# A change to a kernel

A Trainium2 kernel in Tile for eight cores. Each change is traced through the code before it is run; then its result is given, and at the end why.

## The inputs

From the reference program:

~~~python
D_MODEL = 2048
BATCH = 1
SEQ = 256
DEPTH = 2
N_A_LAYERS = DEPTH // 2
N_B_LAYERS = DEPTH - N_A_LAYERS
EPS = 1e-6
SSM_EXPAND = 2
D_INNER = SSM_EXPAND * D_MODEL
SSM_HEAD_DIM = 64
SSM_HEADS = D_INNER // SSM_HEAD_DIM
SSM_GROUPS = 8
SSM_HEADS_PER_GROUP = SSM_HEADS // SSM_GROUPS
D_STATE = 128
CONV_WIDTH = 4
SSD_CHUNK = 128
D_BC = SSM_GROUPS * D_STATE
D_XBC = D_INNER + 2 * D_BC
D_IN_PROJ = D_INNER + D_XBC + SSM_HEADS
ATT_HEAD_DIM = 128
ATT_HEADS = D_MODEL // ATT_HEAD_DIM
D_ATT = ATT_HEADS * ATT_HEAD_DIM
Q_BLOCK = 128
FFN_MULT_OF = 256
D_FF = -(-8 * D_MODEL // (3 * FFN_MULT_OF)) * FFN_MULT_OF
kernel_name = 'yoco_mamba2_fox_hybrid'
~~~

The reference program's inputs, by name, type and shape, before any split over the cores:

~~~text
x: bfloat16 [1, 256, 2048]
a_norm_w: bfloat16 [1, 2048]
a_in_proj: bfloat16 [1, 2048, 10304]
a_conv_w: bfloat16 [1, 4, 6144]
a_conv_b: bfloat16 [1, 6144]
a_dt_bias: bfloat16 [1, 64]
a_A_log: bfloat16 [1, 64]
a_D: bfloat16 [1, 64]
a_gnorm_w: bfloat16 [1, 4096]
a_out_proj: bfloat16 [1, 4096, 2048]
kv_norm_w: bfloat16 [2048]
w_kvf: bfloat16 [2048, 4112]
b_f: bfloat16 [16]
k_norm_w: bfloat16 [128]
b_norm_w: bfloat16 [1, 2048]
w_q: bfloat16 [1, 2048, 2048]
q_norm_w: bfloat16 [1, 128]
w_o: bfloat16 [1, 2048, 2048]
ffn_norm_w: bfloat16 [2, 2048]
w_gate_up: bfloat16 [2, 2048, 11264]
w_down: bfloat16 [2, 5632, 2048]
~~~

## The kernel

This version passes the check below. Parts that the changes do not touch are left out, as marked.

~~~python
import concourse.bass as bass
import concourse.tile as tile
from concourse import mybir
F32 = mybir.dt.float32
F16 = mybir.dt.float16
BF = mybir.dt.bfloat16
ACT = mybir.ActivationFunctionType
ALU = mybir.AluOpType
AX = mybir.AxisListType
G8 = [list(range(8))]
EPS = 1e-6
NSLOT = 13
# ... lines 13 to 18 stand in the diff
        "a_out_proj": (None, c, None),
        "w_down": (None, c, None),
        "w_q": (None, None, c),
        "w_o": (None, c, None),
    }
def kernel(tc, ins, outs):
    nc = tc.nc
    V, S, T, Pq, SP = nc.vector, nc.scalar, nc.tensor, nc.gpsimd, nc.sync
    from contextlib import ExitStack
    with ExitStack() as es:
        es.enter_context(tc.manual_schedule())
        pool = lambda n, b, **k: es.enter_context(tc.tile_pool(name=n, bufs=b, **k))
        cst = pool("cst", 1)
        wp = pool("wp", NSLOT)
        tmp = pool("tmp", 1)
        psb = pool("psb", 1, space=bass.MemoryType.PSUM)
        share = {}
        for h in range(2):
            for n, g in (("xt", "A"), ("snd", "A"), ("xT", "B"), ("gg", "C"), ("y", "C"), ("lgs", "C"), ("sz", "D"), ("t1_", "D"),
                         ("dec", "E"), ("jk", "E"), ("t2_", "E"), ("xa", "F"), ("act", "F"), ("xn", "G"), ("gb", "G"), ("yn", "H"), ("qk", "H"),
                         ("yT", "I"), ("pT", "I"), ("xdt", "J"), ("pn", "J"), ("gt", "L"), ("yo", "L"), ("zt", "L"), ("xk", "N"), ("u5", "N"), ("gs", "M"), ("et", "M"), ("xw", "M")):
                share[f"{n}{h}"] = f"{g}{h}"
        def tt(shape, dt, name):
            return tmp.tile(shape, dt, name=name, tag=share.get(name, name))
        bank_order = [7, 1, 3, 0, 2, 5, 4, 6]
        nbank = [0]
        def acc(dt=F32, b=None):
            if b is None:
                b = bank_order[nbank[0] % 8]
                nbank[0] += 1
            return psb.tile([128, 512], dt, name="acc", tag=f"b{b}")
        big = acc
        mm = lambda out, l, r, st, sp: T.matmul(out, lhsT=l, rhs=r, start=st, stop=sp, skip_group_check=True)
        S.preload_act_table_set("natural_log_exp_and_others")
        vec = cst.tile([16, 128], BF, name="vec")
        vecb = cst.tile([42, 128], BF, name="vecb")
        cw = cst.tile([5, 768], BF, name="cw")
# ... lines 56 to 58 left out
        S.dma_start(out=vec[:], in_=r2(ins["a_norm_w"][0, :]))
# ... lines 60 to 66 left out
        I32 = cst.tile([128, 128], F32, name="I32")
# ... lines 68 to 70 left out
        ps = nc.sync.partition_id()
# ... lines 72 to 79 left out
        for lo, n, src in ((0, 8, ins["a_dt_bias"][0:1, bass.ds(pp * 8, 8)]), (8, 8, ins["a_A_log"][0:1, bass.ds(pp * 8, 8)])):
            Pq.dma_start(out=rowv[:, lo:lo + n], in_=src)
        Pq.dma_start(out=rowv[:, 16:18], in_=ins["b_f"][bass.ds(pp * 2, 2)].unsqueeze(0))
        def late_loads():
# ... lines 84 to 94 left out
            Pq.dma_start(out=vecb[24:40, :], in_=r2(ins["b_norm_w"][0, :]))
            Pq.dma_start(out=vecb[40:41, :], in_=r2(ins["k_norm_w"][:]))
            Pq.dma_start(out=vecb[41:42, :], in_=r2(ins["q_norm_w"][0, :]))
        kp = lambda ap: ap.rearrange("(k p) c -> p k c", p=128)
        wdmas = []
        def wdma(out, in_, throttle=AHEAD):
            n = 2
            for d in out.shape:
                n *= d
            i = SP.dma_start(out=out, in_=in_).ins
            if throttle:
                left = throttle - n
                for name, m in reversed(wdmas):
                    left -= m
                    if left < 0:
                        tc.add_manual_dep(i, name, mybir.DependencyInfo(mybir.DependencyClass.Sync, mybir.DependencyReason.DATA), reason="queue depth")
                        break
            wdmas.append((i.name, n))
        def wtile():
            return wp.tile([128, WSLOT], BF, name="w", tag="w")
        def load_cols(src, col, n=256, throttle=AHEAD, parts=None):
            t = wtile()[:, 0:16 * n].rearrange("p (k c) -> p k c", k=16)
            for i in range(4):
                for lo, sz, c in (parts or ((0, n, col),)):
                    wdma(t[:, 4 * i:4 * i + 4, lo:lo + sz], kp(src[i * 512:(i + 1) * 512, bass.ds(c, sz)]), throttle)
            return [t[:, i, :] for i in range(16)]
        ip = ins["a_in_proj"][0]
        wdtt = cst.tile([128, 16, 8], BF, name="wdt")
        wfb = cst.tile([128, 16, 2], BF, name="wfb")
        wbc = load_cols(ip, 0, 256, False, ((0, 128, ps * 128 + 8192), (128, 128, ps * 128 + 9216)))
        wdma(wdtt[:], kp(ip[:, bass.ds(ps * 8 + 10240, 8)]), False)
        wxs = [load_cols(ip, ps * 512 + 4096 + i * 256, 256, False) for i in range(2)]
        wz = [load_cols(ip, ps * 512 + i * 256, 256, False) for i in range(2)]
        def load_rows(src, nfull, last, throttle=AHEAD):
            res = []
            n = nfull + (1 if last else 0)
            for g in range((n + 1) // 2):
# ... lines 132 to 148 stand in the diff
                for g in range(6):
                    n = 3 if g < 5 else 1
                    if p == 0:
                        ts.append(wtile()[:].rearrange("p (k c) -> p k c", k=3))
# ... lines 153 to 163 stand in the diff
        T.transpose(q[:, 0:16], vec[:], Ibf[0:16, 0:16])
        V.tensor_copy(anw[:], q[:, 0:16])
        def rsq(out, ss, n):
            w = out.shape[1]
            t = tt([128, 4], F32, name="rsqt")
            Pq.tensor_scalar(out=t[:, 0:w], in0=ss, scalar1=1.0 / n, scalar2=EPS, op0=ALU.mult, op1=ALU.add)
            Pq.tensor_tensor(out=out, in0=t[:, 0:w], in1=mhalf[:, 0:w], op=ALU.pow)
        def softplus_tail(x, w, nm):
            t = tt([128, 8], F32, name="sp_" + nm)
            V.scalar_tensor_tensor(out=t[:, 0:w], in0=x, scalar=-1.0, in1=x, op0=ALU.mult, op1=ALU.max)
            S.activation(t[:, 0:w], t[:, 0:w], ACT.Exp, scale=-1.0)
            S.activation(t[:, 0:w], t[:, 0:w], ACT.Ln, bias=1.0)
            return t[:, 0:w]
        def bcast_rows(rst, nm, half=None, b=None):
            q = acc(F32, b)
            mm(q[:, 0:128], rst.to_broadcast([128, 128]), I32[:], True, True)
# ... lines 180 to 183 left out
            t2 = tt([128, 128], F16, name="rh_" + nm)
            S.copy(t2[:], q[:, 0:128])
            return t, t2
        rcvA = [cst.tile([128, 8, 256], F16, name=f"rcvA{h}") for h in range(2)]
        rcvG = [cst.tile([128, 8 * 129], F32, name=f"rcvG{h}") for h in range(2)]
# ... lines 189 to 196 stand in the diff
            return bk, lambda m: bk[m // 4][:, (m % 4) * 128:(m % 4 + 1) * 128]
# ... lines 198 to 205 stand in the diff
        class Send:
            def __init__(self, h, scale=1.0):
                self.h, self.scale = h, scale
                self.snd = tt([128, 16, 128], F16, name=f"snd{h}")
            def evict(self, i, bank, eng):
                d = self.snd[:, 4 * i:4 * i + 4, :].rearrange("p a b -> p (a b)")
                if eng is S:
                    S.activation(d, bank[:], ACT.Copy, scale=self.scale)
                else:
                    V.tensor_scalar(out=d, in0=bank[:], scalar1=self.scale, scalar2=None, op0=ALU.mult)
            def go(self):
                s, dst = next(semi), rcvA[self.h][:]
                inc = cc.remote_dma_broadcast_einops(dst, self.snd[:].rearrange("p (s b) c -> p s (b c)", s=8), remote_sem=s, rearrange="R p S f -> S p R f")
                cc.wait_inc(s, inc, acquire=[dst])
        def send(bk, h, scale=1.0):
            x = Send(h, scale)
            for i in range(4):
                x.evict(i, bk[i], (V, S)[i % 2])
            x.go()
        def reduce(h):
            r = rcvA[h]
            t1 = tt([128, 4, 256], F16, name=f"t1_{h}")
            t2 = tt([128, 2, 256], F32, name=f"t2_{h}")
            V.tensor_tensor(out=t1[:], in0=r[:, 0:4, :], in1=r[:, 4:8, :], op=ALU.add)
            V.tensor_tensor(out=t2[:], in0=t1[:, 0:2, :], in1=t1[:, 2:4, :], op=ALU.add)
            V.tensor_tensor(out=t2[:, 0, :], in0=t2[:, 0, :], in1=t2[:, 1, :], op=ALU.add)
            hr = hres[h][:].rearrange("p a b -> p (a b)")
            V.tensor_tensor(out=hr, in0=hr, in1=t2[:, 0, :], op=ALU.add)
        rst = [None, None]
        def reduce_pe(h):
            q = acc()
            mm(q[:, 0:256], I32[:], hres[h][:].rearrange("p a b -> p (a b)"), True, False)
            for r in range(8):
                mm(q[:, 0:256], I16[:], rcvA[h][:, r, :], False, r == 7)
            return q
        def gather(h, nw, src=None):
            pl32 = tt([128, 129], F32, name=f"pl{h}")
            pl = pl32[:].bitcast(F16)
            sq = tt([128, 2, 128], BF, name=f"sq{h}")
            sv = hres[h][:].rearrange("p a b -> p (a b)") if src is None else src[:, 0:256]
            S.activation(sq[:].rearrange("p a b -> p (a b)"), sv, ACT.Square)
            if nw is None:
                V.tensor_copy(pl[:, 0:256], sv)
            else:
                for b in range(2):
                    V.tensor_scalar(out=pl[:, 128 * b:128 * b + 128], in0=sv[:, b * 128:(b + 1) * 128], scalar1=nw[:, b:b + 1], scalar2=None, op0=ALU.mult)
            q = acc()
            for b in range(2):
                mm(q[:, 0:1], sq[:, b, :], onesb[:, 0:1], b == 0, b == 1)
            V.tensor_copy(pl32[:, 128:129], q[:, 0:1])
            s = next(semi)
            inc = cc.remote_dma_broadcast_einops(r32B[h], pl32[:], remote_sem=s, repeat="R p f -> S p R f")
            cc.wait_inc(s, inc, acquire=[r32B[h]])
            if src is not None:
                V.tensor_copy(hres[h][:].rearrange("p a b -> p (a b)"), sv)
# ... lines 261 to 266 left out
        xT, xr, xch, xrb = [], [], [], []
# ... lines 268 to 279 left out
        for h in range(2):
            t = tt([128, 16, 128], F16, name=f"xT{h}")
            for j in range(4):
                q = acc(BF, (3, 4, 5, 6, 7, 2, 0, 1)[4 * h + j])
                for i in range(4):
                    T.transpose(q[:, i * 128:(i + 1) * 128], xt[h][:, (4 * j + i) * 128:(4 * j + i + 1) * 128], Ibf[:])
                if j != 3:
                    V.tensor_tensor(out=t[:, 4 * j:4 * j + 4, :], in0=q[:].rearrange("p (a b) -> p a b", a=4),
                                    in1=anw[:, 4 * j:4 * j + 4].unsqueeze(2).to_broadcast([128, 4, 128]), op=ALU.mult)
                else:
                    for i in range(4):
                        S.activation(t[:, 4 * j + i, :], q[:, i * 128:(i + 1) * 128], ACT.Copy, scale=anw[:, 4 * j + i:4 * j + i + 1])
            xT.append(t)
        x_sq(1)
        U32 = cst.tile([128, 128], F32, name="U32")
        Pq.affine_select(U32[:], ones32[:], [[1, 128]], ALU.is_ge, 0.0, base=0, channel_multiplier=-1)
        msk = cst.tile([128, 256], F32, name="msk")
        V.memset(msk[:], 0.0)
        Pq.affine_select(msk[:, 128:256], msk[:, 128:256], [[-1, 128]], ALU.is_ge, -1e30, base=0, channel_multiplier=1)
        mneg = cst.tile([128, 4, 128], BF, name="mneg")
# ... lines 300 to 302 left out
        I16 = cst.tile([128, 128], F16, name="I16")
        V.tensor_copy(I16[:], I32[:])
        UO = cst.tile([128, 256], F16, name="UO")
# ... lines 306 to 308 left out
        Uq = cst.tile([128, 128], F16, name="Uq")
        V.tensor_scalar(out=Uq[:], in0=U32[:], scalar1=0.25, scalar2=None, op0=ALU.mult)
        onesb = cst.tile([128, 128], BF, name="onesb")
        V.memset(onesb[:], 1.0)
        mhalf = cst.tile([128, 4], F32, name="mhalf")
        V.memset(mhalf[:], -0.5)
        x_rstd(0)
# ... lines 316 to 321 stand in the diff
        V.tensor_copy(cwT[:].rearrange("p (a b) -> p a b", a=6), q[:, 0:48].rearrange("p (a b) -> p a b", a=6)[:, :, 0:5])
        dg = wtile()[:, 0:3840].rearrange("p (a b) -> p a b", a=30)
        def diag(lo, hi):
            for i in range(5 * lo, 5 * hi):
# ... lines 326 to 336 stand in the diff
        bc = cst.tile([128, 18], F32, name="bc")
        q = acc(F32, 5)
        mm(q[:, 0:18], onesb[0:1, :], rowv[:], True, True)
        V.tensor_copy(bc[:], q[:, 0:18])
        dtb, bfv = bc[:, 0:8], bc[:, 16:18]
        aneg = cst.tile([128, 8], F32, name="aneg")
        S.activation(aneg[:], bc[:, 8:16], ACT.Exp)
        V.tensor_scalar(out=aneg[:], in0=aneg[:], scalar1=-1.0, scalar2=None, op0=ALU.mult)
        dcol = cst.tile([128, 4], F32, name="dcol")
        dD = cst.tile([128, 4, 128], F16, name="dD")
        def diag_d():
            V.tensor_scalar(out=dcol[:], in0=dcb[:], scalar1=0.5, scalar2=None, op0=ALU.mult)
            for j in range(4):
                V.tensor_scalar(out=dD[:, j, :], in0=I16[:], scalar1=dcol[:, j:j + 1], scalar2=None, op0=ALU.mult)
        dr = tt([128, 2, 8], F32, name="dtr")
        for h in range(2):
            V.scalar_tensor_tensor(out=dr[:, h, :], in0=bcp[h][:, 256:264], scalar=xr[h][:], in1=dtb, op0=ALU.mult, op1=ALU.add)
            xrb.append(bcast_rows(xr[h][:], f"x{h}", None, 6 + h))
        xn = [tt([128, 6, 132], F16, name=f"xn{h}") for h in range(2)]
        def xn_evict(h, src, j0, nb):
# ... lines 357 to 361 left out
            V.tensor_tensor(out=t[:, j0:j0 + nb, 3:131], in0=src.rearrange("p (a b) -> p a b", a=nb),
                            in1=xrb[h][:].unsqueeze(1).to_broadcast([128, nb, 128]), op=ALU.mult)
        fl = lambda t: t[:].rearrange("p a b -> p (a b)")
        sp = tt([128, 16], F32, name="sp_d")
        V.scalar_tensor_tensor(out=sp[:], in0=fl(dr), scalar=-1.0, in1=fl(dr), op0=ALU.mult, op1=ALU.max)
        S.activation(sp[:], sp[:], ACT.Exp, scale=-1.0)
        S.activation(sp[:], sp[:], ACT.Ln, bias=1.0)
        xn_evict(0, bcp[0][:, 0:256], 4, 2)
        dt2 = tt([128, 2, 8], F32, name="dt")
        V.scalar_tensor_tensor(out=fl(dt2), in0=fl(dr), scalar=0.0, in1=sp[:], op0=ALU.max, op1=ALU.add)
        av = tt([128, 2, 8], F32, name="av")
        V.tensor_tensor(out=av[:], in0=dt2[:], in1=aneg[:].unsqueeze(1).to_broadcast([128, 2, 8]), op=ALU.mult)
        xn_evict(1, bcp[1][:, 0:256], 4, 2)
        ah = tt([128, 16], F16, name="ah")
        V.tensor_scalar(out=ah[:], in0=fl(av), scalar1=-60000.0, scalar2=None, op0=ALU.max)
        V.tensor_scalar(out=fl(dt2), in0=fl(dt2), scalar1=0.5, scalar2=None, op0=ALU.mult)
        V.tensor_scalar(out=xch[0][:], in0=xr[0][:], scalar1=0.5, scalar2=None, op0=ALU.mult)
        V.tensor_scalar(out=xch[1][:], in0=xr[1][:], scalar1=0.5, scalar2=None, op0=ALU.mult)
# ... lines 380 to 392 left out
        ssd = [dict(), dict()]
# ... lines 394 to 400 left out
        def decay(h, banks):
# ... lines 402 to 405 left out
            S.activation(cbm[:], o, ACT.Copy, scale=0.25)
            if h == 0:
                q = acc(F16, 4)
                T.transpose(q[:, 0:128], xa[0][:, 4, :], I16[:])
                Bt = d["Bt"] = tt([128, 128], F16, name="Bt")
                S.activation(Bt[:], q[:, 0:128], ACT.Copy, scale=0.5)
            dec = d["dec"] = tt([128, 8, 128], F16, name=f"dec{h}")
            for g in range(2):
                q = acc(F32, banks[g])
                mm(q[:], Ibf[:], mneg[:].rearrange("p a b -> p (a b)"), True, False)
                for k in range(4):
                    i = 8 * h + 4 * g + k
                    mm(q[:, k * 128:(k + 1) * 128], ah[:, i:i + 1].to_broadcast([128, 128]), U16, False, True)
# ... lines 419 to 421 left out
        def decay_mul(h):
            d = ssd[h]
            if h == 0:
                w = d["w"] = tt([128, 8], F32, name="w0")
                V.tensor_copy(w[:], d["dec"][:, :, 127])
            V.tensor_tensor(out=d["dec"][:], in0=d["dec"][:], in1=d["cbm"][:].unsqueeze(1).to_broadcast([128, 8, 128]), op=ALU.mult)
        state16 = cst.tile([128, 512], F16, name="state16")
        b8 = lambda a: a.unsqueeze(2).to_broadcast([128, a.shape[1], 64])
        v8 = lambda a, n=8: a.rearrange("p (a b) -> p a b", a=n)
        xdt = [tt([128, 8, 64], F16, name=f"xdt{h}") for h in range(2)]
        def ssd_x(hs, c, b):
            q = acc(F16, b)
            for i, h in enumerate(hs):
                for j in range(2):
                    T.transpose(q[:, i * 256 + j * 128:i * 256 + (j + 1) * 128], xa[h][:, 2 * c + j, :], I16[:])
            for i, h in enumerate(hs):
                V.tensor_tensor(out=xdt[h][:, 4 * c:4 * c + 4, :], in0=v8(q[:, i * 256:i * 256 + 256], 4), in1=b8(dt2[:, h, 4 * c:4 * c + 4]), op=ALU.mult)
        xw = tt([128, 8, 64], F16, name="xw0")
        def ssd_w():
            Pq.tensor_tensor(out=xw[:], in0=xdt[0][:], in1=b8(ssd[0]["w"][:]), op=ALU.mult)
# ... lines 442 to 448 stand in the diff
            for j in range(4):
                mm(q[:, j * 128:(j + 1) * 128], xa[h][:, j, :], dD[:, j, :], j == 0, False)
            for k in range(8):
                mm(q[:, k * 64:(k + 1) * 64], d["dec"][:, k, :], xdt[h][:, k, :], False, True)
            y = tt([128, 8, 64], F32, name=f"y{h}")
            d["y2"] = fl(y)
            if h == 1:
                q2 = acc(F32, b2)
                mm(q2[:], xa[1][:, 5, :], state16[:], True, True)
# ... lines 458 to 460 left out
        def gate_z(h, z):
            d = ssd[h]
            e = tt([128, 512], F32, name=f"zt{h}")
            S.activation(e[:], z[:], ACT.Tanh, scale=xch[h][:])
            sz = d["sz"] = tt([128, 512], F32, name=f"sz{h}")
            V.scalar_tensor_tensor(out=sz[:], in0=e[:], scalar=1.0, in1=z[:], op0=ALU.add, op1=ALU.mult)
        def gate(h):
            d = ssd[h]
            y, sz = d["y2"], d["sz"]
            V.tensor_tensor(out=y, in0=d["yp"][:] if h == 0 else y, in1=sz[:], op=ALU.mult)
            ss = tt([128, 1], F32, name=f"yss{h}")
            r = d["yr"] = tt([128, 1], F32, name=f"yr{h}")
            S.activation(sz[:], y, ACT.Square, scale=xch[h][:], accum_out=ss[:])
            rsq(r[:], ss[:], 512)
        def gate_n(h):
            d = ssd[h]
            yn = d["yn"] = tt([128, 512], F16, name=f"yn{h}")
            V.tensor_scalar(out=yn[:], in0=d["y2"], scalar1=d["yr"][:], scalar2=xch[h][:], op0=ALU.mult, op1=ALU.mult)
        def gate_t(h, b):
            q = acc(F16, b)
            for j in range(4):
                T.transpose(q[:, j * 128:(j + 1) * 128], ssd[h]["yn"][:, j * 128:(j + 1) * 128], I16[:])
            yT = ssd[h]["yT"] = tt([128, 4, 128], F16, name=f"yT{h}")
            V.tensor_tensor(out=yT[:], in0=q[:].rearrange("p (a b) -> p a b", a=4), in1=gnw.unsqueeze(2).to_broadcast([128, 4, 128]), op=ALU.mult)
        xsp = [acc(F32, 2), acc(F32, 0)]
        def xs_mm(c, ks):
            for k in ks:
                for h in range(2):
                    for j in range(2):
                        mm(xsp[c][:, h * 256 + j * 128:h * 256 + (j + 1) * 128], wxs[c][k][:, j * 128:(j + 1) * 128], xT[h][:, k, :], k == 0 and h == 0 and j == 0, k == 15)
        zp = [None, None]
        def z_mm(h, ks):
            if zp[h] is None:
                zp[h] = acc(F32, (7, 2)[h])
            for k in ks:
                for c in range(2):
                    mm(zp[h][:, c * 256:(c + 1) * 256], xT[h][:, k, :], wz[c][k], k == 0 and c == 0, k == 15)
        wo = load_rows(ins["a_out_proj"][0], 4, 0, NEAR)
# ... lines 499 to 511 left out
        xs_mm(1, range(7, 12))
        decay_mul(0)
        ssd_x((0, 1), 0, 3)
        xs_mm(1, range(12, 16))
# ... lines 516 to 536 stand in the diff
        T.transpose(q[:, 0:42], vecb[:], Ibf[0:42, 0:42])
        S.copy(prm[:], q[:, 0:42])
        gnw = prm[:, 0:4]
# ... lines 540 to 556 stand in the diff
            for b in range(2):
                T.transpose(q[:, h * 256 + b * 128:h * 256 + (b + 1) * 128], xo[h][:, b * 128:(b + 1) * 128], Ibf[:])
# ... lines 559 to 565 stand in the diff
        class Ffn:
            def __init__(self, h, wg, wd):
                self.h, self.wg, self.wd = h, wg, wd
                self.b = [None] * 4
            def blk(self, i):
                r = rcvB[self.h]
                bi, j, lo = ([(0, j, j * 128) for j in range(4)] + [(1, 0, 512), (1, 1, 640), (1, 2, 1280)]
                             + [(2 + j // 2, j % 2, 768 + j * 128) for j in range(4)])[i]
                if j == 0:
                    self.b[bi] = acc()
                out = self.b[bi][:, j * 128:(j + 1) * 128]
                for k in range(16):
                    mm(out, self.wg[k][:, lo:lo + 128], r[:, k // 2, (k % 2) * 128:(k % 2 + 1) * 128], k == 0 and j == 0, k == 15)
            def scale_a(self):
                get_rst(self.h)
            def scale_b(self):
                self.rb, self.rh = bcast_rows(rst[self.h][:], f"f{self.h}", True)
            def act_g(self):
# ... lines 584 to 588 left out
                V.tensor_tensor(out=g[:], in0=b0[:].rearrange("p (a b) -> p a b", a=4), in1=self.rb[:].unsqueeze(1).to_broadcast([128, 4, 128]), op=ALU.mult)
                S.activation(t[:], g[:], ACT.Tanh, scale=0.5)
                V.scalar_tensor_tensor(out=gs[:], in0=t[:], scalar=1.0, in1=g[:], op0=ALU.add, op1=ALU.mult)
                V.tensor_tensor(out=gs[:], in0=gs[:], in1=self.rh[:].unsqueeze(1).to_broadcast([128, 4, 128]), op=ALU.mult)
            def act_u(self, i):
                sl = slice(2 * i, 2 * i + 2)
                V.tensor_tensor(out=self.act[:, sl, :], in0=self.b[2 + i][:, 0:256].rearrange("p (a b) -> p a b", a=2), in1=self.gs[:, sl, :], op=ALU.mult)
            def act_r(self):
# ... lines 597 to 599 left out
                eb = tt([128, 2, 128], F32, name=f"eb{h}")
                u5 = tt([64, 128], F32, name=f"u5{h}")
                V.tensor_tensor(out=gb[:], in0=self.b[1][:, 0:384].rearrange("p (a b) -> p a b", a=3), in1=self.rb[:].unsqueeze(1).to_broadcast([128, 3, 128]), op=ALU.mult)
                S.activation(eb[:], gb[:, 0:2, :], ACT.Tanh, scale=0.5)
# ... lines 604 to 624 stand in the diff
            def hk(self, k):
                return rcvB[self.h][:, k // 2, (k % 2) * 128:(k % 2 + 1) * 128]
            def proj(self, w):
                b = acc()
                for k in range(16):
                    mm(b[:, 0:w[k].shape[1]], self.hk(k), w[k], k == 0, k == 15)
# ... lines 631 to 635 left out
            def v_mm(self):
                self.v = self.proj(self.wv)
            def norm(self):
                h, kf, q = self.h, self.kf, self.q
                get_rst(h)
                r = rst[h]
# ... lines 642 to 648 left out
                for i in range(4):
                    S.activation(jk[:], (kf, q)[i // 2][:, (i % 2) * 128:(i % 2 + 1) * 128], ACT.Square, scale=r[:], accum_out=ss[:, i:i + 1])
# ... lines 651 to 654 left out
                S.activation(t[:], t[:], ACT.Exp, scale=-1.0)
                S.activation(t[:], t[:], ACT.Ln, bias=1.0)
                V.tensor_scalar(out=sc[:], in0=sc[:], scalar1=r[:], scalar2=None, op0=ALU.mult)
                for i, src in ((0, kf), (2, q)):
                    V.tensor_tensor(out=qk[:, i:i + 2, :], in0=src[:, 0:256].rearrange("p (a b) -> p a b", a=2),
# ... lines 660 to 666 stand in the diff
                for i in range(4):
                    T.transpose(q[:, i * 128:(i + 1) * 128], self.qk[:, i, :], I16[:])
                self.qT = tt([128, 2, 128], F16, name=f"qT{h}")
                q4 = q[:].rearrange("p (a b) -> p a b", a=4)
                V.tensor_scalar(out=kT[:, :, h * 128:(h + 1) * 128], in0=q4[:, 0:2, :], scalar1=knw, scalar2=None, op0=ALU.mult)
                V.tensor_scalar(out=self.qT[:], in0=q4[:, 2:4, :], scalar1=qnw, scalar2=128 ** -0.5, op0=ALU.mult, op1=ALU.mult)
            def logits(self):
                h = self.h
                n = self.n = 128 * (h + 1)
                lg = acc()
                for d in range(2):
                    mm(lg[:, d * 256:d * 256 + n], self.qT[:, d, :], kT[:, d, 0:n], d == 0, False)
                    if h == 1:
                        mm(lg[:, d * 256:d * 256 + 256], nh[0][:, d:d + 1].to_broadcast([128, 128]), UO[:], False, False)
                    mm(lg[:, d * 256 + n - 128:d * 256 + n], nh[h][:, d:d + 1].to_broadcast([128, 128]), U16, False, True)
                lgs = tt([128, 2, 256], F32, name=f"lgs{h}")
                mx = tt([128, 2], F32, name=f"mx{h}")
                lg3 = lg[:].rearrange("p (a b) -> p a b", a=2)
                mk = msk[:, 256 - n:256]
                V.tensor_tensor(out=lgs[:, :, 0:n], in0=lg3[:, :, 0:n], in1=mk.unsqueeze(1).to_broadcast([128, 2, n]), op=ALU.add)
                V.tensor_reduce(out=mx[:], in_=lgs[:, :, 0:n], axis=AX.X, op=ALU.max, negate=True)
                rsum = tt([128, 2], F32, name=f"rsum{h}")
                pn = self.pn = tt([128, 2, 256], F16, name=f"pn{h}")
                for d in range(2):
                    S.activation(lgs[:, d, 0:n], lgs[:, d, 0:n], ACT.Exp, bias=mx[:, d:d + 1], accum_out=rsum[:, d:d + 1])
                V.reciprocal(rsum[:], rsum[:])
                V.tensor_tensor(out=pn[:, :, 0:n], in0=lgs[:, :, 0:n], in1=rsum[:].unsqueeze(2).to_broadcast([128, 2, n]), op=ALU.mult)
            def tr_p(self):
                q = acc(F16)
                pT = self.pT = tt([128, 4, 128], F16, name=f"pT{self.h}")
                nb = self.h + 1
                for d in range(2):
                    for j in range(nb):
                        i = d * nb + j
                        T.transpose(q[:, i * 128:(i + 1) * 128], self.pn[:, d, j * 128:(j + 1) * 128], I16[:])
                V.tensor_copy(pT[:, 0:2 * nb, :].rearrange("p a b -> p (a b)"), q[:, 0:2 * nb * 128])
            def pv(self):
                nb = self.h + 1
                q = acc()
                for d in range(2):
                    for j in range(nb):
                        mm(q[:, d * 128:(d + 1) * 128], vt[j][:, d * 128:(d + 1) * 128], self.pT[:, d * nb + j, :], j == 0, j == nb - 1)
                self.oT = tt([128, 2, 128], F16, name=f"oT{self.h}")
                S.copy(self.oT[:].rearrange("p a b -> p (a b)"), q[:, 0:256])
            def out(self):
                self.bk = partials_mm(self.wo, [self.oT[:, d, :] for d in range(2)])
        vt = [cst.tile([128, 256], F16, name=f"vt{h}") for h in range(2)]
        kT = cst.tile([128, 2, 256], F16, name="kT")
        nh = [cst.tile([128, 2], F16, name=f"nh{h}") for h in range(2)]
        wkt = wtile()[:].rearrange("p (k c) -> p k c", k=16)
        for i in range(4):
            wdma(wkt[:, 4 * i:4 * i + 4, 0:256], kp(ins["w_kvf"][i * 512:(i + 1) * 512, bass.ds(ps * 256, 256)]))
        wk = [wkt[:, k, 0:256] for k in range(16)]
        SP.dma_start(out=wfb[:], in_=kp(ins["w_kvf"][:, bass.ds(ps * 2 + 4096, 2)]))
        wq = load_rows_k(ins["w_q"][0])
        wv = load_cols(ins["w_kvf"], ps * 256 + 2048)
        wao = load_rows(ins["w_o"][0], 2, 0)
        f16 = lambda w: [t.bitcast(F16) for t in w]
        def scaled(w, nw, ks, eng):
            for k in ks:
                if eng is S:
                    S.activation(w[k].bitcast(F16), w[k], ACT.Copy, scale=nw[:, k:k + 1])
                else:
                    V.tensor_scalar(out=w[k].bitcast(F16), in0=w[k], scalar1=nw[:, k:k + 1], scalar2=None, op0=ALU.mult)
        F = Ffn(0, wg, wd)
        F.blk(0)
        F.scale_a()
        reduce(1)
        F.blk(1)
        F.blk(2)
        F.scale_b()
        F.blk(3)
        gather(1, fnw0)
        F.blk(4)
        F.act_g()
# ... lines 742 to 758 stand in the diff
        x.go()
        scaled(wq, bnw, range(16), V)
        scaled(wv, kvw, range(8), S)
# ... lines 762 to 832 stand in the diff
        F.act_u(1)
        x = Send(0, 0.5)
# ... lines 835 to 863 stand in the diff
        G.blk(7)
        G.blk(8)
        G.act_u(0)
        G.blk(9)
# ... lines 868 to 899 stand in the diff
~~~

## The check

Each version is built for the chip and then run in the instruction-level simulator with its race detector on. The run must end, and the outputs must be finite and agree with the reference within bounds. A version can fail by a data race, a semaphore race, a deadlock, NaN or inf, wrong values, a read of memory that it has not written, or a refusal by the build. The simulator fills memory that was never written with NaN and refuses most reads of bytes that still belong to an earlier tile. Tile gives a tile its slot at its first write; tiles of one tag take their slots in the order in which the code first writes them, while other ready work may be reordered; a deadlock over slots is found when the kernel is built.

## Change 1, to the kernel above

~~~diff
--- before.py
+++ after.py
@@ -13,6 +13,8 @@
 WSLOT = 4224
 AHEAD = 1750000
 NEAR = 800000
+CLOSE = 600000
+TIGHT = 400000
 def input_shard_spec():
     c = ("core_a", "core_b", "hbm")
     return {
@@ -132,17 +134,21 @@
                 t = wtile()[:, 0:4096].rearrange("p (k c) -> p k c", k=2)
                 for i in range(min(2, n - 2 * g)):
                     k = 2 * g + i
-                    p = 128 if k < nfull else last
                     for j in range(2):
-                        wdma(t[0:p, i, j * 1024:(j + 1) * 1024], src[k * 128:k * 128 + p, j * 1024:(j + 1) * 1024], throttle)
-                    res.append(t[0:p, i, :])
+                        c = slice(j * 1024, (j + 1) * 1024)
+                        if k < nfull:
+                            wdma(t[:, i, c], src[k * 128:k * 128 + 128, c], throttle)
+                        else:
+                            wdma(t[0:last, i, c], src[k * 128:k * 128 + last, c], throttle)
+                            wdma(t[last:128, i, c], src[k * 128 + last - 128:k * 128, c], throttle)
+                    res.append(t[:, i, :])
             return res
         def load_rows_k(src):
             t = wtile()[:, 0:4096].rearrange("p (k c) -> p k c", k=16)
             for i in range(4):
                 wdma(t[:, 4 * i:4 * i + 4, :], kp(src[i * 512:(i + 1) * 512, :]))
             return [t[:, i, :] for i in range(16)]
-        def load_gu(l):
+        def load_gu(l, near):
             w = ins["w_gate_up"][l]
             ts = []
             for p, parts in enumerate((((0, 704, 0), (704, 64, 5632 + 640)), ((768, 640, 5632),))):
@@ -153,11 +159,11 @@
                     rows = slice(g * 384, g * 384 + n * 128)
                     for lo, sz, off in parts:
                         if sz == 64:
-                            wdma(ts[g][:, 0:n, lo:lo + sz], kp(w[rows, bass.ds(ps * 704 + off, sz)]), NEAR)
+                            wdma(ts[g][:, 0:n, lo:lo + sz], kp(w[rows, bass.ds(ps * 704 + off, sz)]), near[p])
                         else:
                             for i in range(n):
                                 k = g * 3 + i
-                                wdma(ts[g][:, i, lo:lo + sz], w[k * 128:k * 128 + 128, bass.ds(ps * 704 + off, sz)], NEAR)
+                                wdma(ts[g][:, i, lo:lo + sz], w[k * 128:k * 128 + 128, bass.ds(ps * 704 + off, sz)], near[p])
             return [ts[k // 3][:, k % 3, :] for k in range(16)]
         anw = cst.tile([128, 16], F32, name="anw")
         q = acc(BF, 2)
@@ -189,8 +195,9 @@
         r32B = [t[:].rearrange("p (r c) -> p r c", r=8) for t in rcvG]
         v16 = lambda n, dt: [t[:, 0:8 * n].bitcast(dt).rearrange("p (r c) -> p r c", r=8) for t in rcvG]
         rcvB, rcvD = v16(129, F16), v16(128, BF)
+        rcvR = cst.tile([128, 2048], F16, name="rcvR")
         hres = [cst.tile([128, 2, 128], F32, name=f"hres{h}") for h in range(2)]
-        cc = es.enter_context(tc.collective(replica_groups=G8, shared_outs=[t[:] for t in rcvA + rcvG], sems=18))
+        cc = es.enter_context(tc.collective(replica_groups=G8, shared_outs=[t[:] for t in rcvA + rcvG + [rcvR]], sems=19))
         semi = iter(cc.sems)
         def new_banks(bs=(None,) * 4):
             bk = [acc(F32, b) for b in bs]
@@ -198,8 +205,8 @@
         def partials_mm(w, rhs, bs=(None,) * 4, mid=None):
             bk, o = new_banks(bs)
             for m in range(16):
-                if m == 12 and mid:
-                    mid()
+                if mid and m == mid[0]:
+                    mid[1]()
                 for k in range(len(w)):
                     mm(o(m), w[k][:, m * 128:(m + 1) * 128], rhs[k], k == 0, k == len(w) - 1)
             return bk
@@ -316,6 +323,13 @@
         x_rstd(1)
         late_loads()
         cwT = cst.tile([128, 30], F32, name="cwT")
+        bcp = [acc(F32, 3), acc(F32, 4)]
+        def bc_mm(ks):
+            for k in ks:
+                for h in range(2):
+                    for j in range(2):
+                        mm(bcp[h][:, j * 128:(j + 1) * 128], wbc[k][:, j * 128:(j + 1) * 128], xT[h][:, k, :], k == 0 and j == 0, k == 15)
+        bc_mm(range(8))
         q = acc(BF, 5)
         for b in range(6):
             T.transpose(q[:, b * 8:b * 8 + 5], cw[:, b * 128:(b + 1) * 128], Ibf[0:5, 0:5])
@@ -326,11 +340,7 @@
                 V.tensor_scalar(out=dg[:, i, :], in0=Ibf[:], scalar1=cwT[:, i:i + 1], scalar2=None, op0=ALU.mult)
         diag(4, 6)
         diag(0, 1)
-        bcp = [acc(F32, 3), acc(F32, 4)]
-        for k in range(16):
-            for h in range(2):
-                for j in range(2):
-                    mm(bcp[h][:, j * 128:(j + 1) * 128], wbc[k][:, j * 128:(j + 1) * 128], xT[h][:, k, :], k == 0 and j == 0, k == 15)
+        bc_mm(range(8, 16))
         for h in range(2):
             for k in range(16):
                 mm(bcp[h][:, 256:264], xT[h][:, k, :], wdtt[:, k, :], False, k == 15)
@@ -442,7 +452,7 @@
         def ssd_state():
             q = acc(F32, 4)
             mm(q[:], ssd[0]["Bt"][:], fl(xw), True, True)
-            S.activation(state16[:], q[:], ACT.Copy, scale=0.5)
+            V.tensor_scalar(out=state16[:], in0=q[:], scalar1=0.5, scalar2=None, op0=ALU.mult)
         def ssd_y(h, b, b2=None):
             d = ssd[h]
             q = d["yp"] = acc(F32, b)
@@ -516,21 +526,22 @@
         for h in range(2):
             xn_evict(h, xsp[1][:, h * 256:(h + 1) * 256], 2, 2)
         diag_d()
-        wg = load_gu(0)
+        wg = load_gu(0, (NEAR, TIGHT))
         z_mm(0, range(0, 4))
         conv(0, 2, 2)
         z_mm(0, range(4, 6))
         conv(1, 2, 2)
         decay(1, (4, 1))
         z_mm(0, range(6, 8))
-        ssd_x((0,), 1, 3)
+        ssd_x((0, 1), 1, 3)
         ssd_w()
         z_mm(0, range(8, 11))
         ssd_y(0, 0)
-        z_mm(0, range(11, 16))
-        ssd_x((1,), 1, 3)
+        decay_mul(1)
+        z_mm(0, range(11, 14))
+        ssd_state()
+        z_mm(0, range(14, 16))
         gate_z(0, zp[0])
-        decay_mul(1)
         gate(0)
         prm = cst.tile([128, 42], F32, name="prm")
         q = acc(BF, 5)
@@ -540,17 +551,14 @@
         knw, qnw = prm[:, 40:41], prm[:, 41:42]
         fnw0, fnw1, kvw, bnw = prm[:, 4:6], prm[:, 6:8], prm[:, 8:24], prm[:, 24:40]
         z_mm(1, range(0, 4))
-        ssd_state()
-        z_mm(1, range(4, 8))
         ssd_y(1, 1, 6)
         gate_n(0)
-        z_mm(1, range(8, 16))
+        z_mm(1, range(4, 16))
         gate_t(0, 4)
         gate_z(1, zp[1])
         gate(1)
-        bk = partials_mm(wo, [ssd[0]["yT"][:, k, :] for k in range(4)], (7, 3, 0, 5))
         gate_n(1)
-        gate_t(1, 6)
+        bk = partials_mm(wo, [ssd[0]["yT"][:, k, :] for k in range(4)], (7, 3, 0, 5), (14, lambda: gate_t(1, 6)))
         send(bk, 0)
         q = acc(BF, 1)
         for h in range(2):
@@ -559,7 +567,7 @@
         for h in range(2):
             S.copy(hres[h][:], q[:, h * 256:(h + 1) * 256].rearrange("p (a b) -> p a b", a=2))
         rq = [None]
-        bk = partials_mm(wo, [ssd[1]["yT"][:, k, :] for k in range(4)], (2, 4, 6, 1), lambda: rq.__setitem__(0, reduce_pe(0)))
+        bk = partials_mm(wo, [ssd[1]["yT"][:, k, :] for k in range(4)], (2, 4, 6, 1), (12, lambda: rq.__setitem__(0, reduce_pe(0))))
         gather(0, fnw0, rq[0])
         send(bk, 1)
         wd = load_rows(ins["w_down"][0], 5, 64, NEAR)
@@ -604,21 +612,14 @@
                 V.tensor_copy(u5[:], gb[64:128, 1, :])
                 V.scalar_tensor_tensor(out=eb[:], in0=eb[:], scalar=1.0, in1=gb[:, 0:2, :], op0=ALU.add, op1=ALU.mult)
                 V.tensor_tensor(out=act[:, 4, :], in0=eb[:, 0, :], in1=gb[:, 2, :], op=ALU.mult)
+                V.memset(act[64:128, 5, :], 0.0)
                 V.tensor_tensor(out=act[0:64, 5, :], in0=eb[0:64, 1, :], in1=u5[:], op=ALU.mult)
-            def down_start(self):
-                self.bk, self.o = new_banks()
             def down_bank(self, j):
                 b = acc()
                 for i, k in enumerate((4, 5, 0, 1, 2, 3)):
-                    p = 128 if k < 5 else 64
                     for m in range(4 * j, 4 * j + 4):
-                        mm(b[:, (m % 4) * 128:(m % 4 + 1) * 128], self.wd[k][:, m * 128:(m + 1) * 128], self.act[0:p, k, :], i == 0 and m % 4 == 0, i == 5)
+                        mm(b[:, (m % 4) * 128:(m % 4 + 1) * 128], self.wd[k][:, m * 128:(m + 1) * 128], self.act[:, k, :], i == 0 and m % 4 == 0, i == 5)
                 return b
-            def down_cols(self, b, ms):
-                for m in ms:
-                    for k in (4, 5, 0, 1, 2, 3):
-                        p = 128 if k < 5 else 64
-                        mm(self.o(8 * b + m), self.wd[k][:, (2 * m + b) * 128:(2 * m + b + 1) * 128], self.act[0:p, k, :], k == 4 and m % 4 == 0, k == 3)
         class Attn:
             def __init__(self, h, wk, wq, wv, wo):
                 self.h, self.wk, self.wq, self.wv, self.wo = h, wk, wq, wv, wo
@@ -660,7 +661,8 @@
                                     in1=sc[:, i:i + 2].unsqueeze(2).to_broadcast([128, 2, 128]), op=ALU.mult)
                 V.tensor_tensor(out=f[:], in0=f[:], in1=t[:], op=ALU.add)
                 V.tensor_scalar(out=nh[h][:], in0=f[:], scalar1=60000.0, scalar2=None, op0=ALU.min)
-                S.activation(vt[h][:], self.v[:, 0:256], ACT.Copy, scale=r[:])
+            def ev_v(self):
+                S.activation(vt[self.h][:], self.v[:, 0:256], ACT.Copy, scale=rst[self.h][:])
             def tr_qk(self):
                 h = self.h
                 q = acc(F16)
@@ -742,17 +744,18 @@
         F.blk(5)
         F.blk(6)
         F.act_r()
+        G = Ffn(1, wg, wd)
+        G.scale_a()
         F.blk(7)
         F.blk(8)
         F.act_u(0)
         F.blk(9)
         F.blk(10)
         F.act_u(1)
-        G = Ffn(1, wg, wd)
-        G.scale_a()
         G.blk(0)
         G.scale_b()
         scaled(wk, kvw, range(16), V)
+        V.tensor_tensor(out=wkt[:, :, 256:258].bitcast(F16), in0=wfb[:], in1=kvw.unsqueeze(2).to_broadcast([128, 16, 2]), op=ALU.mult)
         x = Send(0, 0.5)
         for j in range(4):
             x.evict(j, F.down_bank(j), (V, S)[j % 2])
@@ -762,71 +765,71 @@
         G.blk(1)
         G.blk(2)
         reduce(0)
-        G.blk(3)
-        G.blk(4)
-        G.blk(5)
+        for i in range(3, 7):
+            G.blk(i)
         gather(0, None)
         G.act_g()
-        G.blk(6)
         G.act_r()
         G.blk(7)
-        V.tensor_tensor(out=wkt[:, :, 256:258].bitcast(F16), in0=wfb[:], in1=kvw.unsqueeze(2).to_broadcast([128, 16, 2]), op=ALU.mult)
-        scaled(wv, kvw, range(8, 16), V)
         G.blk(8)
         G.act_u(0)
+        scaled(wv, kvw, range(8, 16), V)
         wk, wq, wv = [wkt[:, k, 0:258].bitcast(F16) for k in range(16)], f16(wq), f16(wv)
+        G.blk(9)
+        G.blk(10)
+        G.act_u(1)
+        wg1 = load_gu(1, (CLOSE, CLOSE))
+        wd1 = load_rows(ins["w_down"][1], 5, 64, NEAR)
         A = Attn(0, wk, wq, wv, wao)
         A.k_mm()
         A.q_mm()
+        A.norm()
+        x = Send(1, 0.5)
+        b = [G.down_bank(j) for j in (0, 1)]
+        A.tr_qk()
+        x.evict(0, b[0], S)
+        x.evict(1, b[1], V)
+        b = G.down_bank(2)
+        A.logits()
+        x.evict(2, b, S)
+        b = G.down_bank(3)
+        x.evict(3, b, S)
+        x.go()
         A.v_mm()
-        A.norm()
-        G.blk(9)
-        G.blk(10)
-        G.act_u(1)
-        wg1 = load_gu(1)
-        wd1 = load_rows(ins["w_down"][1], 5, 64, NEAR)
-        A.tr_qk()
-        x = Send(1, 0.5)
-        b = [G.down_bank(0)]
-        A.logits()
-        x.evict(0, b[0], S)
-        b = [G.down_bank(j) for j in (1, 2)]
+        A.ev_v()
         A.tr_p()
-        x.evict(1, b[0], V)
-        x.evict(2, b[1], S)
-        b = G.down_bank(3)
         A.pv()
-        x.evict(3, b, V)
-        x.go()
         A.out()
         send(A.bk, 0)
         gather(1, None, reduce_pe(1))
-        gather(0, fnw1, reduce_pe(0))
+        rq = reduce_pe(0)
         B = Attn(1, wk, wq, wv, wao)
         B.k_mm()
+        gather(0, fnw1, rq)
         B.q_mm()
+        B.norm()
         B.v_mm()
-        B.norm()
+        B.ev_v()
         F = Ffn(0, wg1, wd1)
+        F.scale_a()
         F.blk(0)
-        F.scale_a()
         F.blk(1)
+        B.tr_qk()
+        F.blk(2)
+        B.logits()
+        F.blk(3)
         F.scale_b()
-        F.blk(2)
-        B.tr_qk()
-        F.blk(3)
-        B.logits()
         F.blk(4)
         F.blk(5)
+        B.tr_p()
+        F.blk(6)
+        B.pv()
         F.act_g()
-        F.blk(6)
-        B.tr_p()
         F.blk(7)
-        B.pv()
+        B.out()
+        send(B.bk, 1)
         F.act_r()
         F.blk(8)
-        B.out()
-        send(B.bk, 1)
         F.act_u(0)
         F.blk(9)
         F.blk(10)
@@ -835,29 +838,37 @@
         for j in range(2):
             x.evict(j, F.down_bank(j), (V, S)[j % 2])
         reduce(1)
+        x.evict(2, F.down_bank(2), S)
         gather(1, fnw1)
-        for j in range(2, 4):
-            x.evict(j, F.down_bank(j), (V, S)[j % 2])
+        x.evict(3, F.down_bank(3), V)
         x.go()
         G = Ffn(1, wg1, wd1)
         G.scale_a()
+        raw = tt([128, 256], F16, name="raw")
+        V.tensor_copy(raw[:], hres[1][:].rearrange("p a b -> p (a b)"))
+        s = next(semi)
+        rR = rcvR[:]
+        inc = cc.remote_dma_broadcast_einops(rR.rearrange("p (r c) -> p r c", r=8), raw[:], remote_sem=s, repeat="R p f -> S p R f")
+        cc.wait_inc(s, inc, acquire=[rR])
         G.blk(0)
+        G.blk(1)
         G.scale_b()
-        for i in range(1, 4):
-            G.blk(i)
+        resB = tt([128, 2, 128], F16, name="resB")
+        pv = nc.vector.partition_id()
+        for b in range(2):
+            V.tensor_copy(resB[:, b, :], rR[:, bass.ds(pv * 128 + b * 1024, 128)])
+        G.blk(2)
+        G.blk(3)
+        reduce(0)
         G.act_g()
         for i in range(4, 7):
             G.blk(i)
         G.act_r()
-        def total_t(h, b, r0, po):
-            q = acc()
-            mm(q[:, 0:128], hres[h][:, b, :], I32[:], True, False)
-            for r in range(8):
-                mm(q[:, 0:128], r0[:, r, :], I16[:], False, r == 7)
-            V.tensor_copy(po, q[:, 0:128])
         poA = tt([128, 256], BF, name="poA")
+        q = acc()
         for b in range(2):
-            total_t(0, b, rcvA[0][:, :, b * 128:(b + 1) * 128], poA[:, b * 128:(b + 1) * 128])
+            mm(q[:, b * 128:(b + 1) * 128], hres[0][:, b, :], I32[:], b == 0, True)
+        V.tensor_copy(poA[:], q[:, 0:256])
         s = next(semi)
         inc = cc.remote_dma_broadcast_einops(rcvD[0], poA[:], remote_sem=s, repeat="R p f -> S p R f")
         cc.wait_inc(s, inc, acquire=[rcvD[0]])
@@ -868,32 +879,34 @@
         G.blk(10)
         G.act_u(1)
         SP.dma_start(out=outs[0][0, 0:128, :], in_=rcvD[0].rearrange("p r c -> p (r c)"))
-        G.down_start()
-        sndB = tt([128, 2, 8, 128], F16, name="snd1")
+        snd = tt([128, 2, 8, 128], F16, name="snd1")
         rA = rcvA[1][:].rearrange("p r c -> p (r c)").rearrange("p (b r c) -> p b r c", b=2, r=8)
         rD = rcvD[1].rearrange("p r c -> p (r c)").rearrange("p (b r c) -> p b r c", b=2, r=8)
-        o4 = outs[0][0, 128:256, :].rearrange("t (r b c) -> t b r c", r=8, b=2)
-        def send_half(b):
-            for i in range(2):
-                d = sndB[:, b, 4 * i:4 * i + 4, :].rearrange("p a b -> p (a b)")
-                if i:
-                    S.activation(d, G.bk[2 * b + i][:], ACT.Copy, scale=0.5)
-                else:
-                    V.tensor_scalar(out=d, in0=G.bk[2 * b + i][:], scalar1=0.5, scalar2=None, op0=ALU.mult)
+        o4 = outs[0][0, 128:256, :].rearrange("t (b r c) -> t b r c", r=8, b=2)
+        def send_half(b, bk, split):
+            d = snd[:, b].rearrange("p a b -> p (a b)")
+            n = 256 if split else 512
+            V.tensor_scalar(out=d[:, 0:512], in0=bk[0][:], scalar1=0.5, scalar2=None, op0=ALU.mult)
+            if split:
+                V.tensor_scalar(out=d[:, 512:768], in0=bk[1][:, 0:256], scalar1=0.5, scalar2=None, op0=ALU.mult)
+            S.activation(d[:, 1024 - n:1024], bk[1][:, 512 - n:512], ACT.Copy, scale=0.5)
             s = next(semi)
-            inc = cc.remote_dma_broadcast_einops(rA[:, b], sndB[:, b], remote_sem=s, rearrange="R p S f -> S p R f")
+            inc = cc.remote_dma_broadcast_einops(rA[:, b], snd[:, b], remote_sem=s, rearrange="R p S f -> S p R f")
             cc.wait_inc(s, inc, acquire=[rA[:, b]])
         def fin_half(b):
             po = tt([128, 128], BF, name=f"poB{b}")
-            total_t(1, b, rA[:, b], po[:])
+            q = acc()
+            mm(q[:, 0:128], resB[:, b, :], I16[:], True, False)
+            for r in range(8):
+                mm(q[:, 0:128], rA[:, b, r, :], I16[:], False, r == 7)
+            V.tensor_copy(po[:], q[:, 0:128])
             s = next(semi)
             inc = cc.remote_dma_broadcast_einops(rD[:, b], po[:], remote_sem=s, repeat="R p f -> S p R f")
             cc.wait_inc(s, inc, acquire=[rD[:, b]])
             SP.dma_start(out=o4[:, b], in_=rD[:, b])
-        G.down_cols(0, range(8))
-        send_half(0)
-        G.down_cols(1, range(4))
+        bk = [G.down_bank(j) for j in range(2)]
+        send_half(0, bk, False)
+        bk = [G.down_bank(j) for j in range(2, 4)]
+        send_half(1, bk, True)
         fin_half(0)
-        G.down_cols(1, range(4, 8))
-        send_half(1)
         fin_half(1)
~~~

### Trace

1. The hunks in order.
 - Two constants, `CLOSE` and `TIGHT`.
 - `load_rows` fills all 128 partitions of a short last block; `load_gu` takes a throttle pair.
 - `rcvR` (4096 bytes a partition) joins `shared_outs`; `sems=19`.
 - `partials_mm` takes `mid` as a pair.
 - `bcp` (banks 3, 4) moves ahead of the bank-5 transposes and is split in two.
 - `ssd_state` evicts on V.
 - The SSD phase is reordered, with `gate_t(1, 6)` inside the first `partials_mm`.
 - `act[64:128, 5, :]` is zeroed and down matmuls use K=128; `down_start` and `down_cols` go.
 - `ev_v` leaves `norm`.
 - The FFN and attention order changes.
 - `raw`, `rcvR` and `resB` are added; the final halves change layout.

2. Does the short row block read unwritten or non-finite data? With `nfull=5, last=64`, k=5 has g=2, i=1. Rows 640..703 go to partitions 0..63, and `src[576:640]` to 64..127. Both ranges lie inside the 704-row shard, so every weight is finite. On the other operand, `V.memset(act[64:128, 5, :], 0.0)` and `V.tensor_tensor(out=act[0:64, 5, :]...` fill block 5. The extra rows add finite times zero. The declaration of `act` is left out, but the writes to blocks 0..3, 4 and 5 cover it.

3. Throttle: `wdma` depends only on earlier names in `wdmas`. For the second part n = 128·640·2 = 163840; `TIGHT` leaves 236160, one predecessor leaves 72320, the second goes negative and is named. No forward edge arises.

4. Weight slots, counted by first writes: wbc 1, wxs 2–3, wz 4–5, dg 6, wo 7–8, wg 9–14, wd 15–17, wk 18, wq 19, wv 20, wao 21, wg1 22–27, wd1 28–30. With 13 slots, wg1 replaces wg (last read `G.blk(10)`, earlier) and wd1 replaces wd, still needed by `G.down_bank`. Can SP's stall there starve those matmuls? They need act (finished by `G.act_u(1)`), wd (loaded) and A's k, q and logits, whose weights 18–19 were loaded earlier and whose `gather(0, None)` was already issued. PE can therefore drain wd, so there is no cycle.

5. Early PSUM. Banks 3 and 4 held xT transposes that V consumed before `x_sq(1)`. `bc_mm(range(8))` starts each bank at k=0, j=0, and `bc_mm(range(8, 16))` has start False throughout. The bank-5 transposes between do not clear bits in 3 or 4, because the Trainium skill's PSUM page limits clearing to the written bank.

6. SSD order. `ssd_x((0, 1), 1, 3)` fills columns 0..511 and reads `xa[1]` blocks 2, 3, produced by the preceding `conv(1, 2, 2)`. `decay_mul(1)` follows `decay(1, (4, 1))`. `ssd_state` takes bank 4 after decay's use, and V writes `state16` (F16 SBUF from fp32 PSUM, legal) before `q2` in `ssd_y(1, 1, 6)` reads it. Its `xw` comes from `ssd_w`, already placed. `gate_t(0, 4)` follows the eviction.

7. Can `gate_t(1, 6)` at m=14 hang? PE waits for `gate_n(1)`, now placed before `partials_mm`; it depends on `gate(1)`, whose inputs need no later PE work. `gnw` exists already. Bank 6's `q2` reader is in lines left out of `ssd_y`, yet the second partials also reused bank 6 after it; the tile release orders both. Banks (7, 3, 0, 5) were read by `gate_z(0)`, `ssd_x`, `gate(0)` and the `prm` copy.

8. Rotating banks, in relative positions. Layer 1: F.b0 0, bcast 1, gather 2, F.b1 3, b2 4, b3 5, G.b0 6, bcast 7, F down 0–3, G.b1 4, gather 5, G.b2 6, G.b3 7. Position 6 reuses G.b0 after `G.act_g()`. Then A.k 0, A.q 1, down 2 and 3, `tr_qk` 4, down 5, logits 6, down 7, v 0, `tr_p` 1, pv 2, out 3–6. Every earlier holder has its reader ahead.

9. Layer 2: `reduce_pe(1)` 7, gather 0, `rq` 1, B.k 2, gather 3, B.q 4, B.v 5, F.b0 6, `tr_qk` 7, logits 0, bcast 1, F.b1 2, `tr_p` 3, pv 4, F.b2 5, B.out 6, 7, 0, 1. Is F.b0 still live when B.out takes 6? `F.act_g()` stands before `B.out()`. F.b3 takes 2 after `F.act_r()`. In the tail, G.b0 0, bcast 1, b1 2, poA 3, b2 4, b3 5, down 6, 7, 0, 1. This closes.

10. `ev_v` reads `rst[self.h]`. Between `A.norm()` and `A.ev_v()` no `get_rst(0)` runs; between `B.norm()` and `B.ev_v()` no `get_rst(1)`. `F.scale_a()` comes after `B.ev_v()` and writes index 0. vt is written before `pv`. Early `G.scale_a()` waits on `gather(1, fnw0)`, already issued. The f-column scaling follows `scaled(wk...)` in other columns, 256:258, and precedes `A.k_mm()`.

11. Semaphores: send0, gather0, send1, gather1 (4); Send0, gather0, Send1 (7); A send, gather1, gather0, B send (11); Send0, gather1, raw, poA (15); two half sends and two half gathers (19). `sems=19` matches.

12. Cross-core overwrite: may a sender overwrite a buffer that a peer still reads?
 - `gather(0, fnw1, rq)` overwrites rcvG0 only after every core's A partials arrived, hence after its k, q and v matmuls.
 - Send0 of F overwrites rcvA0 after gather 10 arrived, which follows each `rq`.
 - `gather(1, fnw1)` follows every B partial.
 - poA overwrites rcvG0 after `reduce(0)` received every F partial.
 - The half sends hit rcvA1 after `gather(1, fnw1)` from all, so after each `reduce(1)`.
 - rcvD[1] halves each follow receipt of the same half from every core, hence all `G.blk` reads.
 - rcvR is written once.

13. Are the new output indices consistent? rcvR holds block 2r+b from core r, the feature blocks in order. `pv * 128 + b * 1024` selects block pv+8b; the largest end is 896+1024+128 = 2048. Down blocks 0..7 go in half 0, one per destination, and 8..15 in half 1. `o4` uses "(b r c)", column b·1024+r·128. All agree. `raw` is copied after `reduce(1)`, and `acquire=[rR]` precedes the resB reads.

14. poA: `reduce(0)` now adds F's partials into `hres[0]`; the two fp32 matmuls then transpose it, with start only at b=0. No partial is counted twice, as the eight rcvA matmuls are gone.

15. In `send_half(1, bk, True)`, V reads `bk[1][:, 0:256]` and S reads columns 256:512 of one bank. The Trainium skill's PSUM page calls concurrent reads a collision. Both are one tile, and Tile serializes two engines on the same bank, so they are ordered. Destinations 512:768 and 768:1024 complete the row.

16. Space grows by 4096+512+512 bytes; the total cannot be formed from printed lines. The V register offset is a plain SBUF free-dimension offset, legal.

17. Weighing: no fault was found. The riskiest new access is the dynamic read of rcvR, closed by `cc.wait_inc(s, inc, acquire=[rR])`. The residual doubts are the unseen space total and the builder's handling of the Vector offset. The forecast is a pass.

Verdict before the run: it passes the check (chance of passing: 83 in 100).

### Result

The version passed the check.

## Why change 1 passed

A near version failed with a data race:

~~~text
concourse.bass_interp.WorkerRaceCondition: Worker process crashed during simulation: 2 (exit code 1), 3 (exit code 1), 4 (exit code 1), 5 (exit code 1), 7 (exit code 1), 8 (exit code 1)
Worker 2 raised bass_rust.RaceCondition: Multi-core race on rcvG0_176: prior op issued by core 1, current op issued by core 3 (detected on core 1)
WRITE(rcvG0_176) without proper synchronization with prior op READ(rcvG0_176) which is core 1 PE instruction #3050, but this WRITE is only synchronized with core 1 PE instructions through #2974.
[cut]
~~~

From that version to this one:

~~~diff
--- before.py
+++ after.py
@@ -196,6 +196,7 @@
         v16 = lambda n, dt: [t[:, 0:8 * n].bitcast(dt).rearrange("p (r c) -> p r c", r=8) for t in rcvG]
         rcvB, rcvD = v16(129, F16), v16(128, BF)
+        rcvR = cst.tile([128, 2048], F16, name="rcvR")
         hres = [cst.tile([128, 2, 128], F32, name=f"hres{h}") for h in range(2)]
-        cc = es.enter_context(tc.collective(replica_groups=G8, shared_outs=[t[:] for t in rcvA + rcvG], sems=19))
+        cc = es.enter_context(tc.collective(replica_groups=G8, shared_outs=[t[:] for t in rcvA + rcvG + [rcvR]], sems=19))
         semi = iter(cc.sems)
         def new_banks(bs=(None,) * 4):
@@ -842,12 +843,12 @@
         x.evict(3, F.down_bank(3), V)
         x.go()
+        G = Ffn(1, wg1, wd1)
+        G.scale_a()
         raw = tt([128, 256], F16, name="raw")
         V.tensor_copy(raw[:], hres[1][:].rearrange("p a b -> p (a b)"))
         s = next(semi)
-        rR = rcvG[0][:, 0:1024].bitcast(F16)
+        rR = rcvR[:]
         inc = cc.remote_dma_broadcast_einops(rR.rearrange("p (r c) -> p r c", r=8), raw[:], remote_sem=s, repeat="R p f -> S p R f")
         cc.wait_inc(s, inc, acquire=[rR])
-        G = Ffn(1, wg1, wd1)
-        G.scale_a()
         G.blk(0)
         G.blk(1)
~~~

The easiest place to break was where the broadcast of `raw` lands. A core sends it after `reduce(1)`, which waits for every peer's B partials. On each core's PE, `B.out()` stands before `F.blk(8)`, `F.blk(9)` and `F.blk(10)`, and those still read `rcvB[0]`, a view of `rcvG[0]`. Having a peer's B partials therefore proves nothing about its last F blocks.

The near version put the block in `rcvG[0][:, 0:1024].bitcast(F16)`. Its message says core 3's WRITE of `rcvG0_176` met core 1's PE READ #3050, while the write was ordered only after core 1's PE through #2974. Likely #3050 is in those late F blocks and #2974 is the end of `B.out()`; the message names neither call.

Here `rR = rcvR[:]` is a buffer of its own, listed in `shared_outs` and the target of this one broadcast, so no earlier reader exists. This broadcast is the only write into `rcvG[0]` that the diff takes away. The diff also moves `G.scale_a()` ahead of `raw`, but a buffer without earlier readers does not depend on that order. `cc.wait_inc(s, inc, acquire=[rR])` orders this core's later `resB` copies after the arrival. It holds no engine and protects no peer's earlier reads, so it could not have saved the near version.

The later reuse of `rcvG[0]` by `poA` is safe: `reduce(0)` first receives every core's F partials, made after `F.blk(10)`. The deciding rule comes from the message: a remote write must follow the receiver's last read.

On a chip. No chip run of this version is shown, and a pass in the simulator leaves that open.

The trace in hindsight. Step 12 decided it: it asked whether a sender can overwrite what a peer still reads, and answered "rcvR is written once". Step 17 named the read side, closed by `cc.wait_inc`; that line covers arrival only, while the hazard shown by the near version is on the write side and is closed by the separate buffer. Steps 6, 7, 8, 9 and 10 lean partly on left-out lines (`conv`, `ssd_y`, `norm`, `get_rst`). The pass settles both doubts of step 17: the space for `rcvR`, `raw` and `resB` suffices, and the builder accepts the offset from `pv`.

To carry over. When a new broadcast reuses a receive buffer, check that what the sender has received proves every peer's last read of it; a partial sent before those reads does not, and a buffer with no earlier reader avoids the question.
